# A change to a kernel

A Trainium2 kernel in raw Bass. Each change is traced through the code before it is run; then its result is given, and at the end why.

## The inputs

From the reference program:

~~~python
D_MODEL = 1024
BATCH = 1
SEQ = 512
DEPTH = 1
D_FF = 2816
A_WIDTH = 512
A_GROUPS = 8
A_GROUP_DIM = A_WIDTH // A_GROUPS
CHUNK = 128
B_HEADS = 8
B_QK_DIM = 64
B_V_DIM = 2 * B_QK_DIM
B_WIDTH = B_HEADS * B_V_DIM
ROPE_THETA = 500000.0
ROT_DIM = B_QK_DIM // 4
Q_BLOCK = 128
NORM_EPS = 1e-6
LN_EPS = 1e-5
COL_SIZES = (D_MODEL, D_MODEL, 2 * A_WIDTH,
             B_HEADS * 2 * B_QK_DIM, B_HEADS * 2 * B_QK_DIM, B_WIDTH)
IN_COLS = sum(COL_SIZES)
COL_SPLITS = tuple(int(c) for c in np.cumsum(COL_SIZES)[:-1])
_first_inputs = first_inputs
_narrow_inputs = first_inputs
D_SSM = 512
SSM_GROUP = 16
N_SSM_GROUPS = D_SSM // SSM_GROUP
SSM_STATE = 64
D_ATTN = D_MODEL - D_SSM
HEAD_DIM = 64
N_Q_HEADS = D_ATTN // HEAD_DIM
N_KV_HEADS = 2
Q_PER_KV = N_Q_HEADS // N_KV_HEADS
KV_DIM = N_KV_HEADS * HEAD_DIM
D_IN = D_SSM + D_ATTN + 2 * KV_DIM
WINDOW = 128
BLOCK = 128
N_BUCKETS = 32
MAX_DISTANCE = 128
CONV_WIDTH = 3
N_MOD = 6
EPS = 1e-6
NEG_INF = -1e30
def setup_inputs(seed=0):
    out = dict(first_inputs(seed))
    for name, value in second_inputs(seed + 1).items():
        if name != "x":
            out[name + "_2"] = value
    return out
def setup_inputs(seed=0):
    import zlib
    import numpy as np
    out = dict(_drawn_inputs(seed))
    spreads = {}
    factors = {'a_ln_gain': 4.415,
     'a_ln_bias': 4.485,
     'b_lambda_q1': 53.12,
     'norm1_w_2': 4.799,
     'lam_re_2': 64.0,
     'lam_im_2': 38.496,
     'log_dt_2': 45.56,
     'ssm_b_re_2': 48.976,
     'ssm_b_im_2': 52.64,
     'ssm_c_re_2': 53.52,
     'ssm_c_im_2': 51.296,
     'b_glu_2': 8.0,
     'q_norm_w_2': 8.0,
     'k_norm_w_2': 8.0,
     'sinks_2': 189.535,
     'out_norm_ssm_2': 6.604,
     'out_norm_attn_2': 6.439,
     'norm2_w_2': 4.353,
     'conv_b_2': 8.0}
    for name, (base, spread) in spreads.items():
        noise = np.random.default_rng([zlib.crc32(name.encode()), seed]).standard_normal(out[name].shape)
        drawn = base * np.exp(spread * noise) if base else spread * noise
        out[name] = jnp.asarray(drawn.astype(out[name].dtype))
    for name, factor in factors.items():
        out[name] = (out[name] * factor).astype(out[name].dtype)
    return out
~~~

## The kernel

This version passes the check below. Parts that the changes do not touch are left out, as marked.

~~~python
import itertools
import math
from contextlib import ExitStack
import numpy as np
import concourse.bass as bass
from concourse import mybir
F32 = mybir.dt.float32
F32R = mybir.dt.float32r
BF16 = mybir.dt.bfloat16
I32 = mybir.dt.int32
ALU = mybir.AluOpType
ACT = mybir.ActivationFunctionType
AX = mybir.AxisListType
P = 128
T = 512
TB = T // P
D = 1024
KD = D // P
# ... lines 19 to 28 left out
NS = 16
SG = 16
# ... lines 31 to 44 left out
CHUNK = 8
NC = T // CHUNK
# ... lines 47 to 88 left out
        self.engine, self.semaphore, self.n = engine, semaphore, 0
# ... lines 90 to 93 left out
def build(nc, inp, rel_onehot, out):
# ... lines 95 to 97 left out
    wb_dram = nc.dram_tensor("chunk_inputs", (P, NS, 2, 2, P // 2), F32).ap()
# ... lines 99 to 102 left out
    with ExitStack() as ctx:
# ... lines 104 to 106 left out
        def S(name):
            if name not in sems:
                sems[name] = ctx.enter_context(nc.semaphore(name))
            return sems[name]
        B = [ctx.enter_context(nc.psum_tensor(f"bank{i}", [P, T], F32)) for i in range(8)]
# ... lines 112 to 115 left out
        tmp = sb("tmp", [P, 6, T])
# ... lines 117 to 136 left out
        def col(name, i):
            t, a, _ = ROWS[name]
            return vec[:, t, a + i:a + i + 1]
# ... lines 140 to 145 left out
        def overlay(size, *tiles):
            assert all(first < size for first, *_ in tiles)
            made = []
            for first, name, shape, dt in tiles:
                with ExitStack() as area:
                    if first:
                        sb(f"under_{name}", [P, first * T], F32, area)
                    made.append(sb(name, shape, dt, area))
            return made
        h_hi, h_lo, tz, ca_out = overlay(
# ... lines 156 to 176 left out
        vg, u_g, ya_hi, ya_lo, qT, kT, vtok, ga, gb, aT, m_hi, m_lo, yb_hi, yb_lo, ln_g, ln_b, wsT, ws_in, bs, qk_raw0, qk_raw1 = overlay(
# ... lines 178 to 180 left out
            (12, "qT", [P, HEADS, T], F32), (20, "kT", [P, HEADS, T], F32), (28, "vtok", [P, TB, D], F32),
            (36, "ga", [P, KD, T], F32),
            (4, "gb", [P, KD, T], F32), (0, "aT", [P, 2, T], F32),
            (12, "m_hi", [P, KD, T], F32R), (36, "m_lo", [P, KD, T], F32R), (20, "yb_hi", [P, KD, T], F32R), (28, "yb_lo", [P, KD, T], F32R),
            (12, "ln_g", [P, A_W], F32), (13, "ln_b", [P, A_W], F32),
            (28, "wsT", [P, A_G, P], F32), (30, "ws_in", [P, A_G, P], F32), (32, "bs", [P, 4, P], F32),
            (36, "qk_raw0", [P, TB, T], F32), (40, "qk_raw1", [P, TB, T], F32),
# ... lines 188 to 203 stand in the diff
        rot_t = powers[:, 3 * NS * NPOW:3 * NS * NPOW + NPOW + NC]
        pw_back = powers_back[:, 0:2 * NS * CHUNK].rearrange("p (w s d) -> p w s d", w=2, s=NS)
        skip = powers_back[:, 2 * NS * CHUNK:].rearrange("p (s h) -> p s h", s=NS)
        SW_UNITS = [(b, n) for b in range(TB) for n in range(NKV)]
        SW_BLOCKS = [(1,) if b == 0 else (0, 1) for b, _ in SW_UNITS]
        SW_BEFORE = [sum(len(k) for k in SW_BLOCKS[:u]) for u in range(len(SW_UNITS) + 1)]
# ... lines 210 to 226 stand in the diff
            return stat[:, first + 4 * (u % 2):first + 4 * (u % 2) + 4]
        sb("shared_area", [P, 2 * KF * T])
        def used(n, quarters=4):
            return 4 * n + quarters
        def panel(buf, n, k, c):
# ... lines 232 to 244 stand in the diff
            tiles, direct = NORM_PARTS[name]
            return NORM_SUM[name] + direct + (direct < tiles)
        HID = {"ffn1": 0, "ffn2": KF, "ffn3": 2 * KF}
        def wait_x(eng, stage, k):
            name, first = X_OF[stage]
            eng.wait_ge(S(name), first + k)
        def pair(i, r):
            return 2 * (i - MOD_END) + r
        def paired(extra):
            return extra is not None and extra >= MOD_END
# ... lines 255 to 258 left out
        MIX = BASE["mixer"]
        MIX2 = BASE["mix2"]
        MIX_PARTS = (("v_gm", 0, 2, 4), ("u_gm", 2, 2, 4), ("qk0", 4, 2, 4), ("qk1", 6, 2, 4), ("qk2", 8, 2, 4),
# ... lines 262 to 264 left out
        PART = {name: (MIX + first, panels, outs) for name, first, panels, outs in MIX_PARTS}
# ... lines 266 to 293 left out
        def load_row(eng, name):
# ... lines 295 to 304 left out
            eng.dma_start(rows[at:at + n, tile, :], source).then_inc(S("rows_landed"), 16)
        block = ctx.enter_context(nc.Block())
        @block.sync
        def _(sp):
            def load(n, source, k, c):
                if isinstance(n, int):
                    if n >= 2:
                        sp.wait_ge(S("w_split"), n - 1)
                else:
                    sp.wait_ge(S("w_split"), n[0] - 1)
                i = n if isinstance(n, int) else n[1]
                sp.dma_start(panel(w_raw, i, k, c), source).then_inc(S(f"w_landed{i % 2}"), 16)
            def load_parameters():
# ... lines 318 to 328 left out
                for half in range(2):
                    sp.dma_start(s5[64 * half:64 * half + SG, 21:23, :].rearrange("h two n -> h (two n)"),
                                 inp["ssm_d_2"].rearrange("o (g h) -> h (o g)", h=SG), allow_slow_non_contiguous=True).then_inc(S("spread_landed"), 16)
# ... lines 332 to 377 left out
            wait_x(sp, "ffn2", KD - 1)
            sp.dma_start(wb[:], wb_dram[:]).then_inc(S("tables_landed"), 16)
# ... lines 380 to 383 left out
            sp.wait_ge(S("pe_done"), used(PART["u2"][0] + 1))
# ... lines 385 to 396 left out
        def _(pool):
# ... lines 398 to 420 left out
            def split(n):
                pool.wait_ge(S("w_hi_done"), n + 1)
                s = n % 2
                pool.tensor_tensor(w_lo[s][:], w_raw[s][:], w_hi[s][:].bitcast(F32), ALU.subtract).then_inc(S("w_split"), 1)
# ... lines 425 to 434 left out
            def norm(name, before):
                tiles, direct = NORM_PARTS[name]
                for k in range(tiles - direct):
                    wait_x(pool, before, k)
                    done(pool.tensor_tensor(tmp[:, min(k, 1), :], x[:, k, :], x[:, k, :], ALU.mult))
                    if k:
                        ins = pool.tensor_tensor(tmp[:, 0, :], tmp[:, 0, :], tmp[:, 1, :], ALU.add)
                        if k < tiles - direct - 1:
                            done(ins)
                ins.then_inc(S("norm_added"), 1)
            norm("nm", "ffn1")
            wait_x(pool, "ffn1", KD - 1)
# ... lines 447 to 456 left out
            wait_x(pool, "mixer", KD - 1)
# ... lines 458 to 469 left out
            for p in range(NS // 2):
                pool.wait_ge(S("prep_step"), 12 * p + 6)
                for part in range(2):
                    pool.dma_start(ca_dram[:, 2 * p:2 * p + 2, part, :], ca[:, p % 2, part, :, SG:]).then_inc(S(f"ca_stored{p % 2}"), 16)
            for r in range(2):
                pool.wait_ge(S(f"pair_stored{r}"), 128 * 4)
            for t in range(2):
                for a in range(CHUNK):
                    late, b = divmod(a, TB)
                    at = 64 * t + SG * b
                    pool.dma_start(kernels_dram[at:at + SG, :, late, :], tz_dram[:, :, t, 2 * P * a:2 * P * a + P]).then_inc(S("kernels_stored"), 16)
            norm("p1", "ffn2")
            wait_x(pool, "ffn2", KD - 1)
# ... lines 483 to 486 left out
        def _(act):
            done = Steps(act, S("act_done"))
            def split(n, i=None):
                if i is None:
                    if n >= END:
                        return
                    i = n
                    act.wait_ge(S(f"w_landed{i % 2}"), 16 * (n // 2 + 1))
                    if n >= 2:
                        act.wait_ge(S("pe_done"), used(n - 2))
                else:
                    act.wait_ge(S(f"w_landed{i % 2}"), (n - (i % 2)) * 8 + 16)
                    act.wait_ge(S("pe_done"), (n - 2) * 4 + 4)
                act.copy(w_hi[i % 2][:], w_raw[i % 2][:]).then_inc(S("w_hi_done"), 1)
            def norm_squares(name, tiles, ready, between={}):
                count, direct = NORM_PARTS[name]
                for d in range(direct):
                    if d in between:
                        split(between[d])
                    ready(act, count - direct + d)
                    if d >= 2:
                        act.wait_ge(S("norm_summed"), NORM_SUM[name] + d - 1)
                    act.activation(tmp[:, 2 + d % 2, :], tiles[:, count - direct + d, :], ACT.Square).then_inc(S("norm_sq"), 1)
# ... lines 510 to 517 stand in the diff
                        act.copy(hi[:, k, :], source).then_inc(S("norm_hi"), 1)
                    else:
                        act.activation(hi[:, k, :], source, ACT.Identity, bias=shift(k)).then_inc(S("norm_hi"), 1)
            def norm(name, tiles, ready, shift=None, panel=None, between={}):
                norm_squares(name, tiles, ready, between)
                norm_root(name)
                split(panel)
                norm_cast(name, shift=shift)
# ... lines 526 to 537 left out
            def stored(i, r):
# ... lines 539 to 548 left out
                for half in range(2):
                    own = slice(64 * half, 64 * half + SG)
                    for s in range(2):
                        rows_v = tz_dram[:, 2 * pair(i, r) + s, half, :]
                        act.dma_start(rows_v.rearrange("h (a c) -> h a c", a=CHUNK)[:, :, 0:P],
                                      g_out[own, r, s].unsqueeze(1).to_broadcast([SG, CHUNK, P])).then_inc(S(f"pair_stored{r}"), 16)
# ... lines 555 to 592 left out
            norm("n1", x, lambda eng, k: wait_x(eng, "start", k), panel=1, between={4: 0})
            act.wait_ge(S("vec_made"), 3)
            act.activation(small[:, 0:KD], cols("c_2"), ACT.Silu).then_inc(S("silu_c"), 1)
# ... lines 596 to 603 left out
            norm("nm", x, lambda eng, k: wait_x(eng, "ffn1", k), panel=BASE["mixer"] + 1)
# ... lines 605 to 629 left out
            def queries_keys(j):
# ... lines 631 to 641 left out
                act.activation(tmp[:, 0:4, :], raw[:], ACT.Square).then_inc(S("qk_sq"), 1)
# ... lines 643 to 687 left out
            def o_out(u):
# ... lines 689 to 724 left out
            norm("n2", x, lambda eng, k: wait_x(eng, "mixer", k), panel=BASE["ffn2"] + 1)
# ... lines 726 to 728 left out
            norm("p1", x, lambda eng, k: wait_x(eng, "ffn2", k), panel=BASE["mix2"] + 1, shift=lambda k: mod[:, k:k + 1])
            n = PART["q2"][0]
            split(n + 2)
            for b in range(TB):
                act.wait_ge(S("pe_done"), used(n + 1, b + 1))
                act.copy(q2_raw[:, b, :], B[b][:]).then_inc(S("q2_out"), 1)
                act.activation(q_sq[:, b, :], B[b][:], ACT.Square).then_inc(S("q2_out"), 1)
# ... lines 736 to 744 left out
            act.activation(k_sq[:], k2_raw[:], ACT.Square).then_inc(S("k2_sq"), 1)
# ... lines 746 to 754 left out
            def u2_moved(b):
                first = PART["u2"][0]
                act.wait_ge(S("pe_done"), used(first, b + 1) if b < 3 else used(first + 1))
                for t in range(2):
                    act.copy(u2t[:, :, t, b, :].rearrange("p (k j) h -> p k j h", k=4),
                             u2_bank(b)[:].rearrange("p (k t j h) -> p t k j h", k=4, t=2, j=4)[:, t]).then_inc(S("u2_out"), 1)
            def u_moved(q):
                act.wait_ge(S("u_t"), q + 1)
                act.copy(uc[:, QUAD * q:QUAD * q + QUAD].rearrange("p s t c -> p (s t c)"), u_bank(q)[:]).then_inc(S("u_moved"), 1)
            def chunk_out(q):
                act.wait_ge(S("o_made"), q + 1)
                act.copy(oc[:, q, :].rearrange("p (a j h) -> p j a h", a=CHUNK, j=4),
                         chunk_bank(q)[:].rearrange("p (j a h) -> p j a h", j=4, a=CHUNK)).then_inc(S("o_out"), 1)
            def sw_exp(u):
                b, n = SW_UNITS[u]
                lo = P if b == 0 else 0
                act.wait_ge(S("sw_max"), u + 1)
                for h in range(4):
                    p = prob[:, u % 2, h, lo:]
                    act.activation(p, p, ACT.Exp, bias=sw_cols(48, u)[:, h:h + 1], accum_out=sw_cols(56, u)[:, h:h + 1]).then_inc(S("sw_exp"), 1)
                act.activation(sw_cols(64, u), sw_cols(64, u), ACT.Exp).then_inc(S("sw_exp"), 1)
            def sw_turned(u):
                if u >= 2:
                    act.wait_ge(S("sw_pv"), u - 1)
                for i, kb in enumerate(SW_BLOCKS[u]):
                    act.wait_ge(S("sw_t"), SW_BEFORE[u] + i + 1)
                    act.copy(pT[:, u % 2, kb, :], B[2 * (u % 2) + kb][:]).then_inc(S("sw_t_out"), 1)
            def sw_out(u):
                b, n = SW_UNITS[u]
                act.wait_ge(S("sw_pv"), u + 1)
                o = B[7][:].rearrange("p (j two q) -> p j two q", j=2, two=2)
                for half in range(2):
                    rows_of = slice(64 * half, 64 * half + 64)
                    act.copy(yat[rows_of, 2 * n:2 * n + 2, b * P:(b + 1) * P], o[rows_of, :, half, :]).then_inc(S("sw_out"), 1)
            def s5_gelu(tiles):
                for t in tiles:
                    act.wait_ge(S("y_t"), t + 1)
                    act.activation(ys[:, t, :].rearrange("p (c t) -> p t c", t=CHUNK), turned_bank(t)[:].rearrange("p (t c) -> p t c", t=CHUNK),
                                   ACT.Gelu_apprx_tanh).then_inc(S("z_out"), 1)
                for t in tiles:
                    act.wait_ge(S("z_out"), t + 1)
                    act.copy(z_hi[:, t, :], ys[:, t, :]).then_inc(S("z_hi_out"), 1)
            def gates(tiles):
# ... lines 798 to 854 stand in the diff
            norm("p2", x, lambda eng, k: wait_x(eng, "mix2", k), panel=BASE["ffn3"] + 1, shift=lambda k: mod[:, 24 + k:25 + k])
            base = BASE["ffn3"]
            with act.Fori(0, GU_STEPS) as i:
                for half in range(2):
                    split(i * 2 + (base + 2 + half), base + half)
# ... lines 860 to 872 left out
            for b in range(TB):
                act.wait_ge(S("out_t"), 2 * b + 2)
                act.copy(x_in[:, b, T:D], B[(2 * b + 1) % 4][:]).then_inc(S("out_turned1"), 1)
        @block.vector
        def _(dve):
            done = Steps(dve, S("dve_done"))
            def split(n, i=None):
                if i is None:
                    if n >= END:
                        return
                    i = n
                dve.wait_ge(S("w_hi_done"), n + 1)
                if not isinstance(n, int) or n:
# ... lines 886 to 892 stand in the diff
                eps = eps_width_col[width]
                dve.wait_ge(S("norm_root"), NORMS.index(name) + 1)
                done(dve.scalar_tensor_tensor(v, sum_bank(name)[:], eps, rstd[:], ALU.add, ALU.mult))
# ... lines 896 to 901 stand in the diff
                        dve.scalar_tensor_tensor(tmp[:, 2 + k % 4, :], tiles[:, k, :], gain(k), rstd[:],
                                                 ALU.mult, ALU.mult).then_inc(S("norm_h"), 1)
                    if k == 5 and panel is not None:
                        split(panel)
                    if k:
                        dve.wait_ge(S("norm_hi"), at + k)
                        h, hi_k = tmp[:, 2 + (k - 1) % 4, :], hi[:, k - 1, :].bitcast(F32)
                        if shift is None:
                            ins = dve.tensor_tensor(lo[:, k - 1, :], h, hi_k, ALU.subtract)
                        else:
                            ins = dve.scalar_tensor_tensor(lo[:, k - 1, :], h, shift(k - 1), hi_k, ALU.add, ALU.subtract)
                        ins.then_inc(S("norm_split"), 1)
# ... lines 914 to 997 left out
            def kernels_read(i):
                dve.wait_ge(S("pair_pe"), pair(i, 1) + 1)
                for r in range(2):
                    if i > MOD_END:
                        dve.wait_ge(S(f"pair_stored{r}"), 128 * (i - MOD_END))
                    for half in range(2):
# ... lines 1004 to 1006 left out
                        dve.tensor_tensor(g_out[own, r, :, 0:SG], g[:, :, 0:SG], skip[own, st, :], ALU.add).then_inc(S("g_read"), 1)
                        dve.tensor_copy(g_out[own, r, :, SG:], g[:, :, SG:]).then_inc(S("g_read"), 1)
            def modulation(g):
# ... lines 1010 to 1018 left out
                dve.wait_ge(S("mod_step"), g * MOD_STEPS + (KD + MOD_SLOTS))
                dve.tensor_copy(mod_hi[:], mod_acc[:]).then_inc(S("mod_step"), 1)
                dve.wait_ge(S("mod_step"), g * MOD_STEPS + (KD + 1 + MOD_SLOTS))
# ... lines 1022 to 1288 left out
            for h in range(HEADS + 1):
                if h < HEADS:
# ... lines 1291 to 1293 left out
                    dve.tensor_scalar(tmp[:, h % 4, :], B[6 + h % 2][:], col("b_subln", 0), 1.0 - LAM_INIT, ALU.mult, ALU.mult).then_inc(S("yb_h"), 1)
# ... lines 1295 to 1330 left out
            def chunks(half):
# ... lines 1332 to 1339 left out
                for i, (a, w) in enumerate(((re, cosine), (im, sine), (im, cosine), (re, sine))):
                    dve.tensor_tensor(t[i], a, w, ALU.mult).then_inc(S("scan_in"), 1)
                dve.wait_ge(S("scan_in"), 4 * half + 2)
                done(dve.tensor_tensor(t[0], t[0], t[1], ALU.add))
                dve.wait_ge(S("scan_in"), 4 * half + 4)
# ... lines 1345 to 1350 left out
                for part, (first, second, op) in enumerate(((cosine, sine, ALU.subtract), (sine, cosine, ALU.add))):
# ... lines 1352 to 1354 left out
                    ins.then_inc(S("scan_out"), 1)
                    dve.wait_ge(S("scan_out"), 2 * half + part + 1)
# ... lines 1357 to 1378 left out
            def sw_max(u):
                b, n = SW_UNITS[u]
                lo = P if b == 0 else 0
# ... lines 1382 to 1386 left out
                for odd in range(2):
                    first = 4 * n + odd
                    dve.wait_ge(S("sw_s"), 2 * u + odd + 1)
                    dve.tensor_tensor(p[:, odd:odd + 3:2, lo:], B[2 * (u % 2) + odd][:].rearrange("p (h k) -> p h k", h=2)[:, :, lo:],
                                      bias[:, first:first + 3:2, lo:], ALU.add).then_inc(S("sw_read"), 1)
# ... lines 1392 to 1397 left out
            def sw_scale(u):
                lo = P if SW_UNITS[u][0] == 0 else 0
                p = prob[:, u % 2, :, lo:]
                dve.wait_ge(S("sw_exp"), 5 * (u + 1))
                done(dve.tensor_tensor(sw_cols(80, u), sw_cols(56, u), sw_cols(64, u), ALU.add))
                done(dve.reciprocal(sw_cols(80, u), sw_cols(80, u)))
                dve.tensor_tensor(p, p, sw_cols(80, u).unsqueeze(2).to_broadcast([P, 4, 2 * P - lo]), ALU.mult).then_inc(S("sw_p"), 1)
            def z_split(tiles):
                for t in tiles:
                    dve.wait_ge(S("z_hi_out"), t + 1)
                    dve.tensor_tensor(z_lo[:, t, :], ys[:, t, :], z_hi[:, t, :].bitcast(F32), ALU.subtract).then_inc(S("z_split"), 1)
            for u in (0, 2):
                sw_max(u)
# ... lines 1411 to 1435 stand in the diff
                    dve.wait_ge(S("pe_done"), used(n + i, 2 * (t % 2) + 2))
                    dve.scalar_tensor_tensor(x[:, t, :], out2_bank(t)[:], mod[:, 16 + t:17 + t], x[:, t, :],
                                             ALU.mult, ALU.add).then_inc(S("mix2_x"), 1)
                if i < panels - 1:
                    split(n + i + 2)
            norm("p2", x, lambda k: gain2[:, 1, k:k + 1], lambda k: mod[:, 24 + k:25 + k], panel=BASE["ffn3"] + 1)
            base = BASE["ffn3"]
            with dve.Fori(0, GU_STEPS) as i:
                for half in range(2):
                    split(i * 2 + (base + 2 + half), base + half)
# ... lines 1446 to 1464 left out
        def _(pe):
# ... lines 1466 to 1469 left out
            def feature_terms(n, k, c, at, hi, lo, wait=None, k0=0):
# ... lines 1471 to 1481 left out
            def token_terms(n, k, c, b, hi, lo, k0=0, own=block_of):
                wh, wl = panel(w_hi, n, k, c), panel(w_lo, n, k, c)
                for i in range(k):
                    yield own(hi[:, k0 + i], b), wh[:, i, :]
                    yield own(hi[:, k0 + i], b), wl[:, i, :]
                    yield own(lo[:, k0 + i], b), wh[:, i, :]
            def stream(out_ap, terms, total, first=True, last=True):
                for i, (stationary, moving) in enumerate(terms):
                    mm = pe.matmul(out_ap, stationary, moving, start=first and i == 0, stop=last and i == total - 1)
                return mm
            def norm(name, only=None):
                tiles, direct = NORM_PARTS[name]
                if direct < tiles:
                    pe.wait_ge(S("norm_added"), ADDED.index(name) + 1)
                    pe.matmul(sum_bank(name)[:], ones[:], tmp[:, 0, :], start=True, stop=False).then_inc(S("norm_summed"), 1)
# ... lines 1497 to 1505 stand in the diff
                return lambda k: pe.wait_ge(S("norm_split"), NORM[name] + k + 1)
            def ready_hi(name):
                return lambda k: pe.wait_ge(S("norm_hi"), NORM[name] + k + 1)
            def by_k(n, banks, hi, lo, wait=None, ks=range(KD), first=0, last=KD - 1, wait_hi=None):
                wh, wl = panel(w_hi, n, KD, PC), panel(w_lo, n, KD, PC)
                for k in ks:
                    if wait_hi:
                        wait_hi(k)
                    for part, terms in enumerate((((wh, hi), (wl, hi)), ((wh, lo),))):
# ... lines 1515 to 1523 left out
            def gate_up(name, h_name, free):
                base = BASE[name]
                for start, stop, mods, extra in PHASES.get(name, ((0, GU_STEPS, False, None),)):
                    with pe.Fori(start, stop) as i:
                        for half in range(2):
                            pe.wait_ge(S("w_split"), i * 2 + (base + half + 1))
# ... lines 1530 to 1567 left out
            def down(name):
# ... lines 1569 to 1571 left out
                with pe.Fori(0, 2) as j:
                    for c in range(8):
                        k0, kn = DOWN_K[c % 4]
                        pe.wait_ge(S("w_split"), j * 8 + (base + c + 1))
# ... lines 1576 to 1612 left out
            def tokens(name, before, first=None, own=block_of, between=None):
                n = PART[name][0]
                for half in range(2):
                    pe.wait_ge(S("w_split"), n + half + 1)
                    wh, wl = panel(w_hi, n + half, 4, T), panel(w_lo, n + half, 4, T)
                    if first and half == 0:
                        for k in range(4):
                            for wait, terms in ((ready_hi, ((h_hi, wh), (h_hi, wl))), (ready, ((h_lo, wh),))):
                                wait(first)(k)
                                for b in range(TB):
                                    for i, (h, w) in enumerate(terms):
                                        mm = pe.matmul(B[b][:], own(h[:, k], b), w[:, k, :], start=k == 0 and wait is ready_hi and i == 0,
# ... lines 1625 to 1629 left out
                    for b in range(TB):
                        if half == 0 and before:
                            pe.wait_ge(S(before[0]), before[1] - 3 + b)
                        if first and b == 0:
                            pe.wait_ge(S("norm_split"), NORM[first] + KD)
# ... lines 1635 to 1639 left out
            def features(name, evac, before, hi, lo, wait=None, start=0, bank=bank_of):
                n, panels, outs = PART[name]
                for t in range(start, outs):
                    i, per = divmod(t, outs // panels)
                    if per == 0:
                        pe.wait_ge(S("w_split"), n + i + 1)
# ... lines 1646 to 1650 left out
                    stream(bank(t)[:], feature_terms(n + i, k, c, per * P, hi, lo, wait if t == start else None), 3 * k)\
# ... lines 1652 to 1692 left out
            def beside_tiles():
                before = "qk_t_out", 14
                for name, hi, lo in (("g_a", h_hi, h_lo), ("a_proj", ya_hi, ya_lo), ("g_b", h_hi, h_lo)):
# ... lines 1696 to 1699 left out
                    for t in range(outs):
                        i, per = divmod(t, outs // panels)
                        if per == 0:
                            pe.wait_ge(S("w_split"), n + i + 1)
# ... lines 1704 to 1711 left out
            tiles = beside_tiles()
# ... lines 1713 to 1766 left out
            for i in range(2):
                pe.wait_ge(S("w_split"), n + i + 1)
                by_k(n + i, [B[2 * i], B[2 * i + 1]], yb_hi, yb_lo, (lambda k: pe.wait_ge(S("yb_split"), k + 1)) if i == 0 else None)
# ... lines 1770 to 1778 left out
            pe.wait_ge(S("w_split"), n + 1)
            for b in range(TB):
                pe.wait_ge(S("q2_out"), 2 * b + 2)
                stream(B[b][:, 0:PC], token_terms(n, KD, PC, b, h_hi, h_lo), 3 * KD).then_inc(S("pe_done"), 1)
            def u2_products():
                first = PART["u2"][0]
                for b, half in ((0, 0), (1, 0), (2, 0), (0, 1), (1, 1), (2, 1), (3, 0), (3, 1)):
                    if b == 0:
                        pe.wait_ge(S("w_split"), first + half + 1)
# ... lines 1788 to 1795 left out
            def project(count):
                for _ in itertools.islice(u2, count):
                    pass
            def turned_queries():
                pe.wait_ge(S("kv2_out"), 3 * TB)
                pe.wait_ge(S("qk2_made"), 1)
                for f in range(4):
                    for b in range(TB):
                        mm = pe.transpose(B[f][:, b * P:(b + 1) * P], q2_raw[:, b, f * P:(f + 1) * P], ident[:])
                    mm.then_inc(S("qk2_t"), 1)
            def turned_keys():
                pe.wait_ge(S("qk2_made"), 2)
                for n in range(NKV):
# ... lines 1809 to 1811 left out
                        for twice in range(2):
                            mm = pe.matmul(B[2 + n][twice * QK:(twice + 1) * QK, b * P:(b + 1) * P], head, ident[:], start=True, stop=True)
# ... lines 1814 to 1821 stand in the diff
                                       u2t[:, QUAD * q + j].rearrange("p t b h -> p (t b h)"), ident[:, half::2], start=True, stop=True)
# ... lines 1823 to 1829 stand in the diff
                    st = NS // 2 * half + s
                    for part in range(2):
                        for late in range(2):
                            for t in range(2):
                                own = slice(64 * t, 64 * t + 64)
                                mm = pe.matmul(input_bank(half, part)[own, s * NC:(s + 1) * NC], wb[own, st, part, late, :],
                                               uc[own, st, late, :], start=late == 0, stop=late == 1)
                mm.then_inc(S("bu"), 1)
            def sw_scores(u):
                b, n = SW_UNITS[u]
                lo = P if b == 0 else 0
                if u == 0:
                    pe.wait_ge(S("qk2_t_out"), 6)
                if u >= 2:
                    pe.wait_ge(S("sw_t_out"), SW_BEFORE[u - 1])
                for slot in range(2):
                    for odd in range(2):
                        half = slice(64 * odd, 64 * odd + 64)
                        mm = pe.matmul(B[2 * (u % 2) + odd][:, slot * 2 * P + lo:(slot + 1) * 2 * P], q2T[half, 2 * n + slot, b * P:(b + 1) * P],
                                       k2T[half, n, (b - 1) * P + lo:(b + 1) * P], start=True, stop=True)
                        if slot:
                            mm.then_inc(S("sw_s"), 1)
            def sw_turn(u):
                pe.wait_ge(S("sw_p"), u + 1)
                for kb in SW_BLOCKS[u]:
                    for h in range(4):
                        mm = pe.transpose(B[2 * (u % 2) + kb][:, h * P:(h + 1) * P], prob[:, u % 2, h, kb * P:(kb + 1) * P], ident[:])
                    mm.then_inc(S("sw_t"), 1)
            def sw_values(u):
                b, n = SW_UNITS[u]
                pe.wait_ge(S("sw_t_out"), SW_BEFORE[u + 1])
# ... lines 1861 to 1867 stand in the diff
                if q == 0:
                    pe.wait_ge(S("tz_landed"), 16)
# ... lines 1870 to 1877 stand in the diff
                            own = slice(64 * t, 64 * t + 64)
                            pe.matmul(chunk_bank(q)[own, j * P:(j + 1) * P], uc[own, QUAD * q + j, late, :], tz[own, QUAD * q + j, late, :],
                                      start=j == 0 and late == 0, stop=False)
            def from_states(q):
                pe.wait_ge(S("ca_landed"), 16)
                pe.wait_ge(S("scan_out"), 2 * (q // 2) + 2)
# ... lines 1884 to 1887 left out
                            mm = pe.matmul(chunk_bank(q)[own, j * P:(j + 1) * P], state[own, part, QUAD * q + j, :], ca_out[own, QUAD * q + j, part, :],
                                           start=False, stop=j == 3 and part == 1)
# ... lines 1890 to 1899 stand in the diff
                        mm = pe.matmul(turned_bank(q)[own, a * NC:(a + 1) * NC],
                                       oc[own, q, a * NC:(a + 1) * NC], ident[own, own],
                                       start=True, stop=True)
                mm.then_inc(S("y_t"), 1)
            def glu(t):
                n = PART["glu"][0]
                if t == 0:
                    pe.wait_ge(S("w_split"), n + 1)
                    pe.wait_ge(S("z_split"), 4)
                    pe.wait_ge(S("z_out"), 4)
# ... lines 1910 to 1923 stand in the diff
            sw_scores(2)
# ... lines 1925 to 1976 stand in the diff
            down("ffn3")
            for b in range(TB):
# ... lines 1979 to 2019 left out
~~~

## The check

Each version is built for the chip and then run in the instruction-level simulator with its race detector on. The run must end, and the outputs must be finite and agree with the reference within bounds. A version can fail by a data race, a semaphore race, a deadlock, NaN or inf, wrong values, a read of memory that it has not written, or a refusal by the build. The simulator fills memory that was never written with NaN and refuses most reads of bytes that still belong to an earlier tile.

## Change 1, to the kernel above

~~~diff
--- before.py
+++ after.py
@@ -188,16 +188,16 @@
         )
         qk_raw = [qk_raw0, qk_raw1]
         (u2t, scan_t, ys, q2T, k2T, v2, wb, gate, uc, oc, rotc, yat, bias, q_sq, k_sq, pT, prob,
-         z_hi, z_lo, yat_sq) = overlay(
+         z_hi, z_lo, yat_sq, ys_sq) = overlay(
             2 * KF,
-            (0, "u2t", [P, NS, 2, TB, SG], F32), (0, "scan_t", [P, 4, NS // 2, NC], F32), (0, "ys", [P, 4, T], F32),
+            (0, "u2t", [P, NS, 2, TB, SG], F32), (12, "scan_t", [P, 4, NS // 2, NC], F32), (16, "ys", [P, 4, T], F32),
             (4, "q2T", [P, 4, T], F32), (8, "k2T", [P, NKV, T], F32), (10, "v2", [P, TB, NKV, 2, QK], F32),
-            (12, "wb", [P, NS, 2, 2, P // 2], F32), (16, "gate", [P, 4, T], F32),
+            (12, "wb", [P, NS, 2, 2, P // 2], F32), (12, "gate", [P, 4, T], F32),
             (20, "uc", [P, NS, 2, NC], F32), (20, "oc", [P, 4, T], F32), (24, "rotc", [P, 2, NS, NC], F32),
             (28, "yat", [P, 4, T], F32), (40, "bias", [P, NQ, 2 * P], F32),
             (4, "q_sq", [P, TB, T], F32), (8, "k_sq", [P, TB, NKV * QK], F32),
             (32, "pT", [P, 2, 2, T], F32), (36, "prob", [P, 2, 4, 2 * P], F32),
-            (12, "z_hi", [P, 4, T], F32R), (24, "z_lo", [P, 4, T], F32R), (4, "yat_sq", [P, 4, T], F32),
+            (0, "z_hi", [P, 4, T], F32R), (24, "z_lo", [P, 4, T], F32R), (4, "yat_sq", [P, 4, T], F32), (20, "ys_sq", [P, 4, T], F32),
         )
         pw = powers[:, 0:2 * NS * NPOW].rearrange("p (w s d) -> p w s d", w=2, s=NS)
         mags = powers[:, 2 * NS * NPOW:3 * NS * NPOW].rearrange("p (s d) -> p s d", s=NS)
@@ -210,17 +210,17 @@
         def u2_bank(b):
             return B[(4, 5, 6, 4)[b]]
         def u_bank(q):
-            return B[(5, 6, 4, 5)[q]]
+            return B[(5, 6, 5, 5)[q]]
         def input_bank(half, part):
             return B[((6, 4), (5, 6))[half][part]]
         def chunk_bank(q):
-            return B[(4, 7, 4, 7)[q]]
+            return B[(4, 7, 4, 5)[q]]
         def turned_bank(q):
-            return B[(5, 6, 4, 5)[q]]
+            return B[(6, 6, 6, 4)[q]]
         def glu_bank(t):
-            return B[(6, 4, 5, 6)[t]]
+            return B[(5, 6, 4, 5)[t]]
         def out2_bank(t):
-            return B[(4, 6, 5, 0, 1, 2, 3, 4)[t]]
+            return B[(0, 1, 2, 3, 4, 6, 7, 0)[t]]
         def sum_bank(name):
             return B[5 if name == "ps" else 7]
         def sw_cols(first, u):
@@ -232,13 +232,13 @@
             return buf[n % 2][:, :k * c].rearrange("p (k c) -> p k c", k=k)
         X_OF = {"start": ("x_turned", 1), "ffn1": ("ffn1_x", 5), "mixer": ("mixer_x", 1), "ffn2": ("ffn2_x", 5),
                 "mix2": ("mix2_x", 1), "ffn3": ("ffn3_x", 5)}
-        NORM_PARTS = {"n1": (KD, KD), "nm": (KD, 2), "n2": (KD, 2), "p1": (KD, 2), "ps": (4, 4), "pa": (4, 4), "p2": (KD, 2)}
+        NORM_PARTS = {"n1": (KD, KD), "nm": (KD, 2), "n2": (KD, 2), "p1": (KD, 2), "pa": (4, 4), "ps": (4, 4), "p2": (KD, 2)}
         NORMS = list(NORM_PARTS)
         NORM, NORM_SQ, NORM_SUM = {}, {}, {}
         for name in NORMS:
             before = [NORM_PARTS[b] for b in NORMS[:len(NORM)]]
             NORM[name] = sum(tiles for tiles, _ in before)
-            NORM_SQ[name] = sum(NORM_PARTS[b][1] for b in NORMS[:len(NORM) - 1] if b != "pa")
+            NORM_SQ[name] = sum(NORM_PARTS[b][1] for b in NORMS[:len(NORM) - 1] if b not in ("pa", "ps"))
             NORM_SUM[name] = sum(direct + (direct < tiles) for tiles, direct in before)
         ADDED = [name for name in NORMS if NORM_PARTS[name][1] < NORM_PARTS[name][0]]
         def sums_of(name):
@@ -510,8 +510,8 @@
             def norm_root(name, width=D):
                 act.wait_ge(S("norm_summed"), sums_of(name))
                 act.activation(rstd[:], sum_bank(name)[:], ACT.Abs_reciprocal_sqrt, scale=1.0 / width, bias=eps_col).then_inc(S("norm_root"), 1)
-            def norm_cast(name, hi=h_hi, shift=None):
-                for k in range(NORM_PARTS[name][0]):
+            def norm_cast(name, hi=h_hi, shift=None, ks=None):
+                for k in range(NORM_PARTS[name][0]) if ks is None else ks:
                     act.wait_ge(S("norm_h"), NORM[name] + k + 1)
                     source = tmp[:, 2 + k % 4, :]
                     if shift is None:
@@ -798,57 +798,62 @@
                 for t in tiles:
                     act.wait_ge(S("pe_done"), used(PART["glu"][0], t + 1))
                     act.activation(gate[:, t, :], glu_bank(t)[:], ACT.Sigmoid, bias=col("b_glu_2", t)).then_inc(S("glu_gate"), 1)
+            sw_exp(0)
             u2_moved(0)
-            u2_moved(1)
-            sw_exp(0)
-            u2_moved(2)
             sw_exp(1)
             sw_turned(0)
+            u2_moved(1)
             sw_turned(1)
             sw_out(0)
+            u2_moved(2)
+            sw_out(1)
+            sw_exp(2)
             u2_moved(3)
-            sw_out(1)
+            sw_exp(3)
             u_moved(0)
-            sw_exp(2)
-            for q in (1, 2, 3):
-                u_moved(q)
-            sw_exp(3)
-            split(PART["glu"][0])
+            u_moved(1)
             sw_turned(2)
             sw_turned(3)
             sw_out(2)
+            sw_exp(4)
+            sw_exp(5)
+            u_moved(2)
             sw_out(3)
+            u_moved(3)
+            split(PART["glu"][0])
+            split(PART["glu"][0] + 1)
             chunk_out(0)
             chunk_out(1)
-            act.wait_ge(S("scan_out"), 4)
-            s5_gelu((0, 1))
+            sw_turned(4)
+            sw_turned(5)
+            s5_gelu((0, ))
+            sw_out(4)
+            s5_gelu((1, ))
+            sw_out(5)
             chunk_out(2)
             chunk_out(3)
+            sw_exp(6)
+            sw_exp(7)
+            sw_turned(6)
             s5_gelu((2, 3))
-            sw_exp(4)
-            sw_exp(5)
-            sw_turned(4)
-            sw_turned(5)
-            gates((0, 1))
-            sw_out(4)
-            gates((2, 3))
-            split(PART["glu"][0] + 1)
-            sw_out(5)
-            sw_exp(6)
-            norm_squares("ps", ys, lambda eng, k: eng.wait_ge(S("glu_out"), k + 1))
-            sw_exp(7)
-            split(PART["glu"][0] + 2)
-            norm_root("ps", T)
-            sw_turned(6)
             sw_turned(7)
             sw_out(6)
             sw_out(7)
             act.wait_ge(S("sw_out"), 2 * len(SW_UNITS))
             for k in range(4):
                 act.activation(yat_sq[:, k, :], yat[:, k, :], ACT.Square).then_inc(S("yat_squared"), 1)
+            gates((0, ))
+            norm_root("pa", T)
+            gates((1, 2))
+            norm_cast("pa", h_hi[:, 4:8], ks=(0, ))
+            gates((3, ))
+            norm_cast("pa", h_hi[:, 4:8], ks=(1, 2, 3))
+            for k in range(4):
+                act.wait_ge(S("glu_out"), k + 1)
+                act.activation(ys_sq[:, k, :], ys[:, k, :], ACT.Square).then_inc(S("ys_squared"), 1)
+            split(PART["glu"][0] + 2)
+            norm_root("ps", T)
             norm_cast("ps", h_hi[:, 0:4])
-            norm_root("pa", T)
-            norm_cast("pa", h_hi[:, 4:8])
             n = PART["w_out2"][0]
             for i in range(3):
                 split(n + i + 2)
@@ -886,7 +891,7 @@
                     dve.wait_ge(S("w_split"), n)
                 s = i % 2
                 dve.tensor_tensor(w_lo[s][:], w_raw[s][:], w_hi[s][:].bitcast(F32), ALU.subtract).then_inc(S("w_split"), 1)
-            def norm(name, tiles, gain, shift=None, hi=None, lo=None, width=D, panel=None):
+            def norm(name, tiles, gain, shift=None, hi=None, lo=None, width=D, panel=None, between={}):
                 hi, lo = (h_hi, h_lo) if hi is None else (hi, lo)
                 count, at = NORM_PARTS[name][0], NORM[name]
                 v, vr = tmp[:, 0, :], tmp[:, 1, :]
@@ -896,6 +901,8 @@
                 done(dve.scalar_tensor_tensor(vr, v, -0.5 / width, rstd[:], ALU.mult, ALU.mult))
                 done(dve.scalar_tensor_tensor(rstd[:], vr, 1.5, rstd[:], ALU.add, ALU.mult))
                 for k in range(count + 1):
+                    if k in between:
+                        between[k]()
                     if k < count:
                         if k >= 4:
                             dve.wait_ge(S("norm_split"), at + k - 3)
@@ -1411,25 +1418,27 @@
                 sw_max(u + 1)
                 sw_scale(u)
                 sw_scale(u + 1)
-            chunks(0)
-            chunks(1)
             sw_max(4)
             sw_max(5)
-            split(PART["glu"][0])
-            z_split(range(4))
+            chunks(0)
             sw_scale(4)
             sw_scale(5)
+            chunks(1)
             sw_max(6)
             sw_max(7)
-            for t in range(4):
+            sw_scale(6)
+            split(PART["glu"][0])
+            sw_scale(7)
+            z_split(range(4))
+            split(PART["glu"][0] + 1)
+            def gated(t):
                 dve.wait_ge(S("glu_gate"), t + 1)
                 dve.tensor_tensor(ys[:, t, :], ys[:, t, :], gate[:, t, :], ALU.mult).then_inc(S("glu_out"), 1)
-            split(PART["glu"][0] + 1)
-            sw_scale(6)
-            sw_scale(7)
+            gated(0)
+            norm("pa", yat, lambda k: col("out_norm_attn_2", k), hi=h_hi[:, 4:8], lo=h_lo[:, 4:8], width=T,
+                 between={0: lambda: gated(1), 1: lambda: gated(2), 3: lambda: gated(3)})
             split(PART["glu"][0] + 2)
             norm("ps", ys, lambda k: col("out_norm_ssm_2", k), hi=h_hi[:, 0:4], lo=h_lo[:, 0:4], width=T)
-            norm("pa", yat, lambda k: col("out_norm_attn_2", k), hi=h_hi[:, 4:8], lo=h_lo[:, 4:8], width=T)
             n, panels, _ = PART["w_out2"]
             for i in range(panels):
                 for t in range(2 * i, 2 * i + 2):
@@ -1497,9 +1506,13 @@
                 for d in range(direct) if only is None else only:
                     if name == "pa":
                         pe.wait_ge(S("yat_squared"), d + 1)
+                        square = yat_sq[:, d, :]
+                    elif name == "ps":
+                        pe.wait_ge(S("ys_squared"), d + 1)
+                        square = ys_sq[:, d, :]
                     else:
                         pe.wait_ge(S("norm_sq"), NORM_SQ[name] + d + 1)
-                    square = yat_sq[:, d, :] if name == "pa" else tmp[:, 2 + d % 2, :]
+                        square = tmp[:, 2 + d % 2, :]
                     pe.matmul(sum_bank(name)[:], ones[:], square, start=direct == tiles and d == 0,
                               stop=d == direct - 1).then_inc(S("norm_summed"), 1)
             def ready(name):
@@ -1814,8 +1827,8 @@
                     mm.then_inc(S("qk2_t"), 1)
             def chunk_turn(q):
                 pe.wait_ge(S("u2_out"), 2 * TB)
-                if q == 3:
-                    pe.wait_ge(S("u_moved"), 1)
+                if q >= 2:
+                    pe.wait_ge(S("u_moved"), (1, 3)[q - 2])
                 for j in range(4):
                     for half in range(2):
                         mm = pe.matmul(u_bank(q)[:, (2 * j + half) * NC:(2 * j + half + 1) * NC],
@@ -1823,7 +1836,7 @@
                 mm.then_inc(S("u_t"), 1)
             def chunk_inputs(half):
                 pe.wait_ge(S("tables_landed"), 32)
-                pe.wait_ge(S("u_moved"), 3 + half)
+                pe.wait_ge(S("u_moved"), 2 + 2 * half)
                 if half:
                     pe.wait_ge(S("scan_in"), 4)
                 for s in range(NS // 2):
@@ -1861,7 +1874,7 @@
                 if u:
                     pe.wait_ge(S("sw_out"), 2 * u)
                 if u == 4:
-                    pe.wait_ge(S("o_out"), 4)
+                    pe.wait_ge(S("o_out"), 2)
                 products(B[7][:], [(v2[:, b - 1 + kb, n].rearrange("p w d -> p (w d)"), pT[:, u % 2, kb, :]) for kb in SW_BLOCKS[u]])\
                     .then_inc(S("sw_pv"), 1)
             def within_chunks(q):
@@ -1870,8 +1883,10 @@
                     pe.wait_ge(S("scan_in"), 4)
                 elif q == 1:
                     pe.wait_ge(S("sw_out"), 2 * 4)
+                elif q == 2:
+                    pe.wait_ge(S("o_out"), 1)
                 else:
-                    pe.wait_ge(S("o_out"), q - 1)
+                    pe.wait_ge(S("scan_in"), 8)
                 for j in range(4):
                     for late in range(2):
                         for t in range(2):
@@ -1890,10 +1905,10 @@
                 mm.then_inc(S("o_made"), 1)
             def turn_back(q):
                 pe.wait_ge(S("o_out"), q + 1)
-                if q < 2:
+                if q == 0:
                     pe.wait_ge(S("scan_in"), 8)
-                if q == 3:
-                    pe.wait_ge(S("z_out"), 1)
+                elif q < 3:
+                    pe.wait_ge(S("z_out"), q)
                 for a in range(CHUNK):
                     for t in range(2):
                         own = slice(64 * t, 64 * t + 64)
@@ -1910,14 +1925,14 @@
                 if t == 3:
                     pe.wait_ge(S("glu_gate"), 1)
                 stream(glu_bank(t)[:], feature_terms(n, 4, T, t * P, z_hi, z_lo), 12).then_inc(S("pe_done"), 1)
+            project(12)
+            turned_queries()
             project(24)
-            turned_queries()
-            project(12)
             turned_keys()
-            project(12)
+            project(6)
             sw_scores(0)
             sw_scores(1)
-            project(30)
+            project(26)
             sw_turn(0)
             project(6)
             sw_turn(1)
@@ -1925,52 +1940,57 @@
             sw_values(0)
             project(6)
             sw_scores(3)
-            project(6)
             sw_values(1)
-            for q in range(4):
-                chunk_turn(q)
-            chunk_inputs(0)
+            project(16)
+            chunk_turn(0)
+            chunk_turn(1)
             sw_turn(2)
             sw_turn(3)
             sw_scores(4)
             sw_values(2)
+            sw_scores(5)
+            chunk_inputs(0)
+            chunk_turn(2)
+            sw_values(3)
+            chunk_turn(3)
+            within_chunks(0)
             chunk_inputs(1)
-            sw_scores(5)
-            sw_values(3)
-            within_chunks(0)
             within_chunks(1)
             from_states(0)
             from_states(1)
+            sw_turn(4)
+            sw_turn(5)
             within_chunks(2)
             within_chunks(3)
             turn_back(0)
+            sw_scores(6)
+            sw_scores(7)
+            sw_values(4)
             turn_back(1)
+            sw_values(5)
             from_states(2)
             from_states(3)
             turn_back(2)
             turn_back(3)
-            glu(0)
-            sw_turn(4)
-            glu(1)
-            sw_turn(5)
-            sw_scores(6)
-            glu(2)
-            sw_scores(7)
-            sw_values(4)
-            glu(3)
-            sw_values(5)
-            norm("ps")
             sw_turn(6)
             sw_turn(7)
             sw_values(6)
             sw_values(7)
+            glu(0)
             norm("pa")
+            glu(1)
+            glu(2)
+            glu(3)
             n = PART["w_out2"][0]
-            for part, ks in enumerate(((0, 1, 2, 3), (4, 5, 6, 7))):
-                for i in range(2):
-                    pe.wait_ge(S("w_split"), n + i + 1)
-                    by_k(n + i, [out2_bank(2 * i), out2_bank(2 * i + 1)], h_hi, h_lo,
-                         lambda k: pe.wait_ge(S("norm_split"), NORM["pa"] + k - 3 if k >= 4 else NORM["ps"] + k + 1), ks)
+            def out2(i, name, ks):
+                pe.wait_ge(S("w_split"), n + i + 1)
+                by_k(n + i, [out2_bank(2 * i), out2_bank(2 * i + 1)], h_hi, h_lo,
+                     lambda k: pe.wait_ge(S("norm_split"), NORM[name] + k % 4 + 1), ks, first=4, last=3)
+            out2(0, "pa", (4, 5, 6, 7))
+            norm("ps")
+            out2(1, "pa", (4, 5, 6, 7))
+            out2(0, "ps", (0, 1, 2, 3))
+            out2(1, "ps", (0, 1, 2, 3))
             features("w_out2", "mix2_x", None, h_hi, h_lo, start=4, bank=out2_bank)
             norm("p2")
             gate_up("ffn3", "p2", lambda i, half: pe.wait_ge(S("ffn3_conv"), i * 8 + (4 * half + 4)))
~~~

### Trace

1. The diff, hunk by hunk.
 - Overlay: scan_t moves from slot 0 to 12, ys from 0 to 16, gate from 16 to 12, z_hi from 12 to 0; ys_sq is new at 20. One slot is T fp32 per partition.
 - Banks: u_bank (5,6,5,5), chunk_bank (4,7,4,5), turned_bank (6,6,6,4), glu_bank (5,6,4,5), out2_bank (0,1,2,3,4,6,7,0).
 - NORM_PARTS swaps pa and ps; NORM_SQ leaves both out.
 - norm_cast gains `ks`; the ScalarE tail is reordered and `ys_squared` added.
 - VectorE norm gains `between`; its tail is reordered with `gated`.
 - TensorE: norm squares, chunk_turn, chunk_inputs, sw_values, within_chunks and turn_back waits, project counts, the order, and `out2` with first=4, last=3.

2. Sizes. u2t is 16·2·4·16 = 2048 elements, slots 0-3. scan_t is 4·8·64 = 2048, slots 12-15. wb is 16·2·2·64 = 4096, slots 12-19. uc is 2048, slots 20-23. rotc is 2048, 24-27. z_hi takes 0-3, gate 12-15, ys 16-19, ys_sq 20-23, beside oc at 20-23. All ends stay below 2·KF if yat at 28 did, so no growth.

3. Does scan_t overwrite wb while it is still read? wb is read by chunk_inputs(0) and chunk_inputs(1). VectorE `chunks(0)` writes `t[i]`, with t from scan_t, by `tensor_tensor(t[i], a, w, ALU.mult)`, after a wait on `bu` in left-out lines (presumably half + 1). chunk_inputs(1) holds `if half: pe.wait_ge(S("scan_in"), 4)`, so it runs after chunks(0) has written all four t parts. It then reads `wb[own, st, part, late, :]` with st = 8..15. wb layout: per st 2·2·64 = 256 elements; st 0..7 is elements 0-2047 = slots 12-15; st 8..15 is slots 16-19. scan_t covers 12-15 only, which half 0 alone reads. chunks(0) follows `bu` of half 0, whose last matmul carries the increment, and the Trainium skill's tensor-engine page says matmuls complete in program order. So scan_t is clear of half 1's wb. ys at 16-19 is written by s5_gelu after y_t, which follows bu of half 1 in TensorE order. The fit is exact.

4. gate at 12-15 over scan_t: gates run after glu matmuls, glu(0) waits `z_split` 4 and z_split(range(4)) stands after chunks(1) on VectorE. The z_split instructions come later than the chunks' scan_t reads, and chunks(1)'s scan_out feeds from_states(2), so o_made, y_t, z_out, z_hi_out. scan_t's last read precedes scan_out, as the state is made from it. Ordered.

5. z_hi at 0-3 over u2t: u2t is read by chunk_turn 0..3. z_hi is written after y_t 1, from turn_back(0), which TensorE issues after chunk_turn(3). Closed by y_t. u2t's former neighbours at 0 (aT) ended before u2t itself. ys_sq at 20 over oc: ys squares wait glu_out 1; oc is last read by turn_back(3), y_t 4, which precedes z_out 4 and glu. Also uc's readers (within_chunks) end before. yat_sq at 4-7 over q2T: q2T is read by sw_scores to u = 7; squares wait sw_out 16. Ordered. z_lo at 24-27 over rotc: read by VectorE's own chunks, earlier, and z_split follows the waits on `scan_out` that `chunks` itself holds.

6. oc over uc at 20-23: chunk_out(q) writes oc[:, q], 512 elements = slot 20+q; uc quad q is 4·2·64 = 512, the same slot. chunk_out(q) waits o_made q+1, after within_chunks(q). chunk_inputs(1) also reads uc quads 2 and 3, and precedes. chunk_out(0) after within_chunks(0); chunk_inputs(0) reads quads 0 and 1, earlier. Clean.

7. Bank 5 and u banks. TensorE order: chunk_turn(0) bank 5, (1) bank 6, ... chunk_inputs(0) banks 6 and 4, chunk_turn(2) bank 5, sw_values(3) bank 7, chunk_turn(3) bank 5, within_chunks(0) bank 4, chunk_inputs(1) banks 5 and 6. u2 banks are (4,5,6,4); chunk_turn waits u2_out 8, everything moved. chunk_inputs(0) waits u_moved 2, so bank 6 has been read. chunk_turn(2) waits u_moved 1 (bank 5 read). chunk_turn(3) waits u_moved 3. chunk_inputs(1): u_moved 4 and scan_in 4. within_chunks(0): scan_in 4, the reads of banks 6 and 4 by chunks(0). Each re-use has a wait.

8. within_chunks(1): bank 7, sw_out 8 (units 0-3 evacuated); sw_out(3) on ScalarE precedes. from_states(0) waits scan_out 2. within_chunks(2): bank 4, o_out 1. within_chunks(3): bank 5, scan_in 8, so chunks(1) has read banks 5 and 6. turn_back(0): bank 6, scan_in 8. turn_back(1): bank 6, z_out 1, the Gelu read. turn_back(2): bank 6, z_out 2. turn_back(3): bank 4; chunk_bank(2) is bank 4, evacuated by chunk_out(2); its wait is o_out 4. Good. chunk_bank(3) bank 5 then glu_bank(0) bank 5: glu(0) waits z_split 4, after o_out 4. glu(1) bank 6: z_out 4 in glu(0) covers Gelu reads of 6. glu(2) bank 4: Gelu 3 read, z_out 4. glu(3) bank 5: glu_gate 1. sw_values(4) bank 7 waits sw_out 8 and o_out 2; chunk_bank(1) read. norm("pa") bank 7 waits yat_squared, after sw_out 16. sum_bank("ps") is 5: norm("ps") matmul waits ys_squared 1; the last reader of bank 5 is gates((3,)), glu_gate 4. ys squares are ScalarE-queued after gates((3,)), strict FIFO; ys_squared 1 follows glu_out 1 only, yet a later ScalarE instruction completing implies earlier ones in FIFO order. The old ps used norm_sq in the same way. Does the race detector accept it? In-order completion per engine is the only sense of a single counter such as pe_done; the kernel has waits such as `z_out` t+1 counted that way. Semaphores' own ordering, though, is per engine here; glu_gate 4 happens on the same engine before ys_squared. sum "pa" bank 7 versus out2_bank(6) = 7: features start at t = 4, banks 4,6,7,0; bank 7's pa sum is read by VectorE before norm_split.

9. Scan order and deadlock. VectorE: sw_max 4 and 5, then chunks(0). sw_max(4) needs sw_s from sw_scores(4) and (5), which TensorE issues before chunk_inputs(0). sw_scores(4) waits `sw_t_out` SW_BEFORE[3]: blocks are 1,1,2,2,2,2,2,2, so SW_BEFORE = 0,1,2,4,6,8,10,12,14. sw_scores(4) needs 4 (units 0-2), sw_scores(5) needs 6 (units 0-3): sw_turn(2), (3) precede on TensorE. ScalarE reaches sw_turned(2) after sw_exp(2), u2_moved(3), sw_exp(3), u_moved(0), u_moved(1). u_moved(1) needs chunk_turn(1), issued earlier. sw_turned(3) waits sw_pv 2, given by sw_values(1). sw_turned(2) waits sw_pv 1. Then sw_out(2) needs sw_values(2), issued after sw_scores(4). sw_exp(4), (5) need sw_max 5, 6. u_moved(2) needs chunk_turn(2), after chunk_inputs(0), which waits u_moved 2: met. sw_out(3): sw_values(3) waits sw_out 6, met. u_moved(3): chunk_turn(3) waits u_moved 3. Passes.

10. Onward: splits of glu 0 and 1 wait pe_done of earlier panels, u2's products. split(glu+1) waits used(glu-1), the last u2 panel; all of project precedes. w_raw landing needs w_split glu-1; for glu+1 the load waits w_split n-1 = glu, meaning splits through glu-1, with VectorE's split of glu later. Fine: glu-1 was split before this section as TensorE's project needs it. chunk_out(0) needs from_states(0), needing scan_out 2 from chunks(0): VectorE next does sw_scale(4), (5), then chunks(1) needing bu 2, issued. chunk_out(1) likewise. sw_turned(4) waits sw_pv 3: given. TensorE sw_turn(4) waits sw_p 5 from sw_scale(4). sw_turn writes bank 2·0+kb; prior read of those banks: sw_max(4). sw_turned(5) needs sw_pv 4. s5_gelu((0,)) needs turn_back(0), o_out 1, scan_in 8. Then z_out, z_hi copy. sw_out(4): TensorE after turn_back(0): sw_scores(6) waits SW_BEFORE[5] = 8, satisfied by sw_turned(4); sw_scores(7) 10, sw_turned(5); sw_values(4) waits sw_out 8. turn_back(1) waits z_out 1. s5_gelu((1,)) then. sw_values(5) waits sw_out 10: sw_out(4) precedes s5_gelu((1,)). chunk_out(2) needs from_states(2), then sw_exp 6 and 7 need sw_max 6, 7. sw_turned(6) waits sw_pv 5 and sw_t of unit 6: TensorE sw_turn(6) stands after turn_back(2) and turn_back(3). turn_back(2) waits o_out 3, z_out 2; turn_back(3) waits o_out 4 only. Then sw_turn(6) waits sw_p 7 from sw_scale(6). ScalarE then s5_gelu((2,3)). sw_turned(7) waits sw_pv 6. sw_values(6) waits sw_out 12. No cycle.

11. VectorE: split(glu) sits between sw_scale 6 and 7 and needs w_hi_done glu+1, earlier on ScalarE, and `w_split` n. z_split(4) needs z_hi_out 4. split(glu+1) next. gated(0) needs glu_gate 1; ScalarE gates((0,)) follows the yat squares; glu(0) needs w_split glu+1. norm("pa") on TensorE between. VectorE norm pa waits norm_summed, norm_root; ScalarE norm_root("pa") before gates((1,2)): needs only TensorE norm pa. between k=0 gated(1), k=1 gated(2) need glu_gate 2, 3: norm_root, gates((1,2)) queue ahead of any norm_h wait. norm_cast ks=(0,) needs norm_h 1, which follows gated(1). gates((3,)) then cast 1..3. VectorE k=1: gated(2), norm_h 2, norm_hi 1; k=3 gated(3) needs glu_gate 4, from gates((3,)), after cast 0. No cycle.

12. tmp hazard: "pa" uses tmp[2..5]; "ps" writes at k = 0..3 without a norm_split wait (k >= 4 only), but after VectorE's wait on norm_root, which follows pa's norm_split 4 through TensorE's out2(0, "pa") and norm_summed; readers in norm_cast pa are covered by norm_hi waits of the pa split. rstd: norm_root("ps") writes it after the ys squares; VectorE's pa multiplies read rstd until norm_h 4; cast k=3 waits that. v is tmp[:, 0]. Good. gated(1) does not touch rstd. p2 after ps: its norm_squares uses tmp slots 2 and 3; the ps reads end before w_out2. Norm_sq for p2: NORMS[:6] without pa, ps: n1 8 + nm, n2, p1 2 each = 14, and norm_sq now counts exactly those. In p2's d >= 2 gate, direct is 2, not used.

13. out2 banks: 0-3 were pT/score banks. sw_turned(7) read 2 and 3, sw_turned(6) 0 and 1; sw_out 16 precedes. out2_bank(4) = 4: glu(2)'s gate read, covered by glu_gate through ys. Bank 6: glu(1). Bank 7 at t = 6: VectorE and ScalarE read of pa sum done before norm_split pa. Bank 0 at t = 7 needs VectorE's mix2 read of out2_bank(0). `features("w_out2", "mix2_x", None, ..., start=4)` has waits in left-out lines. Previously t = 7 took bank 4, same as t = 0; now bank 0, same as t = 0: the same distance of seven. Bank 7 for p2 sum: out2_bank(6) = 7, read by mix2_x 7; norm("p2") waits norm_added, and the Pool sums wait x tiles 0..5 only, mix2_x 6. The first matmul into bank 7 is `pe.matmul(sum_bank(name)[:], ones[:], tmp[:, 0, :], start=True...)` after norm_added. X_OF mix2 is first + k, k to 5: mix2_x 6, covering t = 0..5. Is t = 6's read of bank 7 by VectorE ordered before that matmul?

14. TensorE order is features t=4..7, then norm("p2"). t = 7 in bank 0 needs mix2_x 1, not t = 6's evacuation. The norm p2 matmul waits norm_added 4th only. VectorE's `scalar_tensor_tensor(x[:, 6], out2_bank(6)...)` waits used(n+3, 2·(6%2)+2) style pe_done, and raises mix2_x to 7. norm_added for p2 needs Pool's tile 5 work: Pool multiplies tile 5 and adds after mix2_x 6. VectorE could still be reading bank 7 for tile 6. Nothing in printed waits of p2 orders t = 6's read before start=True: the pe norm code has no mix2 wait. Before the change banks 4,6,5,0,1,2,3,4 held no 7, so sum bank 7 was free. The direct squares (tiles 6, 7) wait norm_sq, but come after the first matmul. The start clears and overwrites bank 7.

15. Does any printed line close it? PE's `if direct < tiles: pe.wait_ge(S("norm_added"), ...)` then the matmul directly. features' left-out lines 1646-1650 hold waits per t on `evac` ("mix2_x"). The form may be a wait for t - start or similar; t = 7 in bank 0 needs mix2_x 1 only. If the lines wait evac t-3, say, t = 7 gives 4. A wait of 7 at t = 7 would serialise the passes and cannot be expected. In practice Pool needs a multiply plus an add after mix2_x 6, while VectorE proceeds with t = 6; its matmul is done long before or just after. A race detector asks for order, not time: mix2_x 6 does not imply 7. VectorE runs t = 6 and t = 7 in i = 3, after mix2_x 6 and no split beyond `i < panels - 1`, so t = 6 and the Pool add do overlap.

16. Weighing: all other bank re-uses close, the scan order has no cycle, and the slot re-uses are ordered. The one open access is p2's first sum matmul into bank 7 against VectorE's read of out2_bank(6). The forecast is a data race on bank 7 unless an unseen wait covers it.

Verdict before the run: it fails with a data race (chance of passing: 22 in 100).

### Result

The version failed with a data race.

~~~text
PsumBankConflict: PSUM bank conflict (core 0): PE WRITE(bank7) and the earlier DVE READ(bank7) both use PSUM bank 7, partitions 0-31, and nothing orders them: the earlier instruction is DVE instruction #1232 and engine PE is only synchronized with DVE instructions through #1230.
Prior Instruction I-5340 : DVE TensorScalarPtr wait:S[pe_done]>=478 out=[dt.float32@x_set+3072:[[4096, 128], [1, 512]]] in=[dt.float32@bank7_set:[[512, 128], [1, 512]], dt.float32@mod_set+22:[[48, 128], [1, 1]], dt.float32@x_set+3072:[[4096, 128], [1, 512]]] op0=AluOpType.mult reverse0=False op1=AluOpType.add reverse1=False apply_transpose=False is_tensor_scalar_addr=False is_scalar_tensor_tensor=True is_tensor_tensor_scan=False negate_second_output=False  update:S[mix2_x]++1
Current Instruction I-11405 :  PE Matmult wait:S[norm_added]>=4 out=[dt.float32@bank7_set:[[512, 128], [1, 512]]] in=[dt.float32@tmp_set:[[3072, 128], [1, 512]], dt.float32@ones_set:[[128, 128], [1, 128]]] start_tensor_calc=True stop_tensor_calc=False tile_size=(128, 128) tile_position=(0, 0)  update:S[norm_summed]++1
~~~

## Trying a fix

Steps 13 to 15 found this: DVE #1232, waiting `pe_done` 478, reads tile 6 from bank 7; PE, waiting `norm_added` 4, knows DVE only through #1230. Tile 6 needs a bank other than p2's sum bank. Bank 5 is free once `ps` is split; no wait is added.

~~~diff
--- before.py
+++ after.py
@@ -221,5 +221,5 @@
             return B[(5, 6, 4, 5)[t]]
         def out2_bank(t):
-            return B[(0, 1, 2, 3, 4, 6, 7, 0)[t]]
+            return B[(0, 1, 2, 3, 4, 6, 5, 0)[t]]
         def sum_bank(name):
             return B[5 if name == "ps" else 7]
~~~

Bank 7 then holds no output tile when p2's first sum starts. Bank 5 last held the `ps` sum; VectorE reads it after `norm_root` and before the splits that `out2(0, "ps", ...)` awaits, so tile 6's write is ordered. Later users of bank 5 in `ffn3` likely wait for p2's normalized tiles, which VectorE makes after tile 6. The main risk is a fault further on, in the last feed-forward part, that the stop at p2 hid. Chance of passing: 82 in 100.

The patched version passed the check.

The run shows that, with tile 6 in bank 5, the check finds no unordered access and no second fault further on; the patched version was not run on a chip. The patch cures the fault: no engine touches bank 7 between the reads of the `pa` sum and p2's sum, no wait is added, and the rest of the change stands. A wait for `mix2_x` 7 before p2's first sum matmul would also order the reported pair; that version was not run. The forecast's word on later users of bank 5 guessed at left-out lines.

## Why change 1 failed

The rule is the message's: accesses by two engines to one PSUM bank in the same group of 32 partitions, here bank 7 and partitions 0-31, need an order between them. A count that covers the tiles summed first says nothing of a later tile that the same engine reads. Before the change, `(4, 6, 5, 0, 1, 2, 3, 4)` kept every output tile out of bank 7.

A run on a chip could go wrong (none was made). The Trainium skill's PSUM page says a TensorE write that meets a VectorE read in one bank and quadrant is not arbitrated: it raises an error, and the read mostly gets wrong data. If the matmul came first, the read would take the sum in place of tile 6's output. Whether the two meet in time is not shown.

The trace in hindsight. The forecast before the run was right. Steps 13 to 15 decided it. The failing run settles the doubt about the left-out lines of `features`: no wait there orders tile 6's read. The pass of the patched version shows that no other fault in the change stops this check.

Step 15's "so t = 6 and the Pool add do overlap" is not shown; only the missing order is. Step 10's "sw_exp 6 and 7 need sw_max 6, 7" holds for the calls, but the awaited counts are `u + 1`: 7 and 8. Step 9's "sw_max(4) needs sw_s from sw_scores(4) and (5)" is too wide: the wait is `2 * u + odd + 1`, 9 and 10 for unit 4, which `sw_scores(4)` alone completes; `sw_scores(5)` serves `sw_max(5)`. The order it draws from this still holds. Step 11's "VectorE norm pa waits norm_summed, norm_root" is wrong in its first wait: of the two, VectorE's `norm` waits for `norm_root` alone, and the wait for `norm_summed` stands in ScalarE's `norm_root`. The order is the same.

Step 3 ("presumably half + 1"), step 4 ("the state is made from it") and step 10 ("the last u2 panel") rested on left-out lines.

To carry over. When a change gives an output tile the PSUM bank of a later sum, check that the waits before the sum's first start matmul, direct or through other engines, cover the evacuation of that very tile, since a sum over the first tiles need not wait for the last ones.
